# A change to a kernel

A Trainium2 kernel in raw Bass. Each change is traced through the code before it is run; then its result is given, and at the end why.

## The inputs

From the reference program:

~~~python
D_MODEL = 1024
BATCH = 1
SEQ = 1024
DEPTH = 2
DEC_BATCH = 8
DEC_SEQ = 16
PAST_LEN = 128
CHUNK = 64
N_MIXERS = 2
N_A = (DEPTH + 1) // 2
N_B = DEPTH // 2
H_A = 4
DK = D_MODEL // (2 * H_A)
DV = D_MODEL // H_A
QK_W = H_A * DK
V_W = H_A * DV
A_PROJ = 2 * QK_W + 2 * V_W + 2 * H_A
GATE_CAP = 15.0
F_BIAS = 3.0
MLP_CHUNK = 128
G_B = 4
MLP_INNER = 2 * D_MODEL
DG = MLP_INNER // G_B
D_FF = -(-8 * D_MODEL // (3 * 256)) * 256
EPS = 1e-6
kernel_name = 'hybrid_mlstm_chunkmlp_stream_step'
_drawn_inputs = setup_inputs
def setup_inputs(seed: int = 0) -> dict:
    key = jax.random.key(seed)
    ks = jax.random.split(key, 24)
    f32 = jnp.float32
    nrm = lambda k, s, sc: jax.random.normal(k, s, f32) * sc
    a_b_gate = jnp.concatenate([
        nrm(ks[8], (N_A, H_A), 0.1),
        F_BIAS + nrm(ks[9], (N_A, H_A), 0.5)], axis=-1)
    return {
        'x_prompt': nrm(ks[0], (BATCH, SEQ, D_MODEL), 1.0),
        'x_sample': nrm(ks[1], (DEC_BATCH, DEC_SEQ, D_MODEL), 1.0),
        'state_C': nrm(ks[2], (DEC_BATCH, N_A, H_A, DV, DK), 0.1),
        'state_n': nrm(ks[3], (DEC_BATCH, N_A, H_A, DK), 0.5),
        'state_m': nrm(ks[4], (DEC_BATCH, N_A, H_A), 0.5),
        'g_mix': 1.0 + nrm(ks[5], (DEPTH, D_MODEL), 0.02),
        'g_ffn': 1.0 + nrm(ks[6], (DEPTH, D_MODEL), 0.02),
        'g_final': 1.0 + nrm(ks[7], (D_MODEL,), 0.02),
        'a_w_in': nrm(ks[10], (N_A, D_MODEL, A_PROJ), D_MODEL ** -0.5),
        'a_b_gate': a_b_gate,
        'a_g_out': 1.0 + nrm(ks[11], (N_A, V_W), 0.02),
        'a_w_out': nrm(ks[12], (N_A, V_W, D_MODEL), V_W ** -0.5),
        'b_w_in': nrm(ks[13], (N_B, D_MODEL, 2 * MLP_INNER), D_MODEL ** -0.5),
        'b_g_v': 1.0 + nrm(ks[14], (N_B, MLP_INNER), 0.02),
        'b_w_s': nrm(ks[15], (N_B, G_B, MLP_CHUNK, MLP_CHUNK), MLP_CHUNK ** -0.5),
        'b_b_s': 1.0 + nrm(ks[16], (N_B, G_B, MLP_CHUNK), 0.02),
        'b_w_out': nrm(ks[17], (N_B, MLP_INNER, D_MODEL), MLP_INNER ** -0.5),
        'f_w_gu': nrm(ks[18], (DEPTH, D_MODEL, 2 * D_FF), D_MODEL ** -0.5),
        'f_w_down': nrm(ks[19], (DEPTH, D_FF, D_MODEL), D_FF ** -0.5),
    }
def setup_inputs(seed=0):
    import zlib
    import numpy as np
    out = dict(_drawn_inputs(seed))
    spreads = {}
    factors = {'g_ffn': 2.974, 'g_final': 2.865, 'a_g_out': 4.658, 'b_g_v': 2.786, 'b_b_s': 5.418}
    for name, (base, spread) in spreads.items():
        noise = np.random.default_rng([zlib.crc32(name.encode()), seed]).standard_normal(out[name].shape)
        drawn = base * np.exp(spread * noise) if base else spread * noise
        out[name] = __import__('jax').numpy.asarray(drawn.astype(out[name].dtype))
    for name, factor in factors.items():
        out[name] = (out[name] * factor).astype(out[name].dtype)
    return out
~~~

## The kernel

This version passes the check below. Parts that the changes do not touch are left out, as marked.

~~~python
from contextlib import ExitStack
import concourse.bass as bass
import concourse.mybir as mybir
from concourse.alu_op_type import AluOpType as ALU
ACT = mybir.ActivationFunctionType
F32 = mybir.dt.float32
F32R = mybir.dt.float32r
P = 128
D = 1024
KD = D // P
SEQ = 1024
DEC_B, DEC_S = 8, 16
NT = (SEQ + DEC_B * DEC_S) // P
NP = SEQ // P
TOK = NT * P
NG = 3
TG = TOK // NG
TPG = NT // NG
H, DK, DV = 4, 128, 256
QK_W, V_W = H * DK, H * DV
# ... lines 21 to 24 left out
G_B = 4
FPG = NF // G_B
# ... lines 27 to 34 stand in the diff
class WeightPhase:
    def __init__(self, before, iterations, slots, back):
# ... lines 37 to 40 left out
    def count(self, i, u, add=0):
        return i * self.n + (self.base + u + add)
# ... lines 43 to 47 left out
W_GATES = WeightPhase(None, 1, [1], [5])
W_HEADS = WeightPhase(W_GATES, H, [2, 0, 1, 2, 0, 2, 1, 0], [3, 2, 3, 3, 3, 2, 4, 3])
# ... lines 50 to 52 left out
W_BV = WeightPhase(W_HEADS, 1, [2 - u % 3 for u in range(2 * V_GROUPS)], [3] * (2 * V_GROUPS))
W_BU = WeightPhase(W_BV, NF // 4, [1, 0, 2, 0], [3, 2, 3, 2])
W_BO = WeightPhase(W_BU, KD // 2, [1, 2, 0, 2], [3, 2, 3, 2])
# ... lines 56 to 61 stand in the diff
def block_of(h, q):
    return ((X_B11, X_B12), (X_B21, X_B22))[h][q % 2]
# ... lines 64 to 76 left out
W_TENSORS = [[2, 1, 0], [1, 0, 2]]
def first_bank(c, q):
# ... lines 79 to 84 stand in the diff
    return step(i, N_POS, POS_LAYER * layer + pos + 1 - (N_POS - N_POS0 if type(i) is not int or i > 0 else 0))
def product(layer, i, kind, s):
# ... lines 87 to 97 left out
U_FREES = [n for n, (u, g) in enumerate(U_PIECES) if g == 0]
U_FREES_LAST = [0, 3, 6, 11]
SPLITS_AFTER = {8: 4, 9: 4, 10: 4, 11: 36}
def u_pieces(i):
    return (U_PIECES_LAST, U_FREES_LAST) if type(i) is int and i == NF // 4 - 1 else (U_PIECES, U_FREES)
def splits_after(n):
# ... lines 104 to 109 stand in the diff
def lo_done(n, g, k):
    return hi_done(n, g, k)
LATE = 2 * TPG
# ... lines 113 to 118 left out
def ticket(name, k=0):
    return [t for t, x in enumerate(TICKETS) if x == name][k]
# ... lines 121 to 126 left out
def build(nc, x_prompt, x_sample, state_C, state_n, state_m, g_mix, g_ffn, g_final,
# ... lines 128 to 131 left out
    with ctx:
# ... lines 133 to 136 left out
        xT = sb("xT", [P, KD, TOK])
# ... lines 138 to 141 left out
        ones = sb("ones", [P, P])
        gains = sb("gains", [P, G_ALL])
# ... lines 144 to 177 left out
        with ExitStack() as part:
            rstd_a = sb("rstd_a", [P, TOK], F32, part)
# ... lines 180 to 182 left out
        with ExitStack() as part:
# ... lines 184 to 189 left out
            dmat = pa("dmat", [P, NT, P])
# ... lines 191 to 205 left out
            pack = pa("pack", [P, H, NQ, NT])
# ... lines 207 to 230 left out
        aT = qw
# ... lines 232 to 258 left out
        ps = [ctx.enter_context(nc.psum_tensor(f"ps{b}", [P, 512], F32)) for b in range(8)]
        def bank(b, n=TG):
            return ps[b % 8][:, 0:n]
# ... lines 262 to 265 left out
        xt_pe, xt_dve, xt_act = sem("xt_pe"), sem("xt_dve"), sem("xt_act")
        gains_turned, gains_ready = sem("gains_turned"), sem("gains_ready")
        gt_rms, a_oscaled = sem("gt_rms"), sem("a_oscaled")
        raw_loaded = [sem("raw_loaded0"), sem("raw_loaded1")]
        hi_split, split, used = sem("hi_split"), sem("units_split"), sem("units_used")
# ... lines 271 to 282 left out
        n_full, n_hi, n_lo = sem("n_full"), sem("n_hi"), sem("n_lo")
# ... lines 284 to 286 left out
        gt_mm, gt_act, gt_scaled, gt_tr, gate_pe, gate_dve, gate_act = (
            sem(x) for x in ("gt_mm", "gt_act", "gt_scaled", "gt_tr", "gate_pe", "gate_dve", "gate_act"))
        a_mm, a_evac, a_sig, v_mm = sem("a_mm"), sem("a_evac"), sem("a_sig"), sem("v_mm")
        x_squared, x_root, row_inverse, row_diag = (
            sem(x) for x in ("x_squared", "x_root", "row_inverse", "row_diag"))
        row_mm, row_ready = sem("row_mm"), sem("row_ready")
# ... lines 293 to 323 left out
        def tok(t, g):
            return t[..., g * TG:(g + 1) * TG]
# ... lines 326 to 331 left out
        def left(layer, t, pos):
            half = pos % 2
# ... lines 334 to 343 left out
        def _(sp):
            def load(phase, i, u, src, width=P):
                ahead = phase.count(i, u, -1)
                if type(ahead) is not int or ahead > 0:
                    sp.wait_ge(split, ahead)
# ... lines 349 to 375 left out
            def head(h):
                def load_vo(u):
                    at = 2 * QK_W + (u % 2) * P + (V_W if u >= 4 else 0)
                    load(W_HEADS, h, u, a_in[:, :, bass.ds(h * DV + at, P)])
                for u, col in enumerate((h * DK, h * DK + QK_W)):
                    if u > 0 or type(h) is not int:
                        load(W_HEADS, h, u, a_in[:, :, bass.ds(col, P)])
                for u in (2, 3):
                    sp.wait_ge(split, W_HEADS.count(h, u, -1))
                    half = a_in[:, KH * (u - 2):KH * (u - 1), bass.ds(h * DV + 2 * QK_W, DV)]
                    sp.dma_start(wide(w_raw[W_HEADS.raw(u)]), half).then_inc(raw_loaded[W_HEADS.raw(u)], 16)
                load_vo(4)
                if type(h) is int:
                    sp.wait_ge(gate_act, 3)
                    for k in range(2):
                        sp.dma_start(row_kept[2 * k:2 * k + 2].rearrange("h q (c p) -> (h q c) p", p=P),
                                     aT[0:2 * NQ * NT, k * P:(k + 1) * P])\
                            .then_inc(rows_kept, 16)
                    sp.wait_ge(rows_kept, 32)
                    sp.wait_ge(gate_dve, 6)
                else:
                    sp.wait_ge(t_pe, h * NTICK)
                sp.dma_start(m_row, row_kept[bass.ds(h, 1), Q_M, :].to_broadcast([P, TOK])).then_inc(m_back, 16)
                sp.dma_start(qw[:, :], row_kept[bass.ds(h, 1), Q_WI, :].to_broadcast([P, TOK])).then_inc(wi_back, 16)
                if type(h) is int:
                    sp.dma_start(m_prompt[0], m_out[0:1, 0, :]).then_inc(stored, 16)
                    sp.dma_start(m_sample[:, 0, :], m_out[0:P:DEC_S, 1, :]).then_inc(stored, 16)
                else:
                    sp.wait_ge(c_stored, h * (16 * 5) + 1)
                for j in range(2):
                    sp.dma_start(c_nat[:, j, :, :], c_in[bass.ds(h, 1), j].rearrange("o v b d -> (o v) b d"))\
                        .then_inc(c_loaded, 16)
                sp.dma_start(n_nat[:, :], n_in[bass.ds(h, 1)].rearrange("o b d -> (o b) d")).then_inc(n_loaded, 16)
                load_vo(5)
                for u in range(6, 8):
                    load(W_HEADS, h, u, a_out[bass.ds(h * 2 + (u - 6), 1)].rearrange("o p n -> (o p) n"))
                sp.wait_ge(t_act, h * N_ACT + taken(ticket("cfin")))
                sp.dma_start(C_prompt[0, 0].rearrange("h (j v) d -> h v j d", j=2)[bass.ds(h, 1)]
                             .rearrange("o v j d -> (o v) j d"), c_out[:, 0:2, :]).then_inc(c_stored, 16)
                sp.dma_start(n_prompt[0, 0].rearrange("h (d o) -> h d o", o=1)[bass.ds(h, 1)]
                             .rearrange("a d o -> (a d) o"), c_out[:, 2, 0:1]).then_inc(c_stored, 16)
                sp.wait_ge(t_dve, h * N_DVE + taken(ticket("un")))
                for j in range(2):
                    sp.dma_start(c_to[bass.ds(h, 1), j].rearrange("o v b d -> (o v) b d"), c_nat[:, j, :, :])\
                        .then_inc(c_stored, 16)
                sp.dma_start(n_to[bass.ds(h, 1)].rearrange("o b d -> (o b) d"), n_nat[:, :]).then_inc(c_stored, 16)
# ... lines 422 to 424 left out
            def ffn(layer, before):
# ... lines 426 to 433 left out
                for c in range(2):
                    sp.wait_ge(split, before.end - c)
# ... lines 436 to 458 left out
            for u in range(2 * V_GROUPS):
                sp.wait_ge(split, W_BV.count(0, u, -1))
# ... lines 461 to 514 left out
        def _(pool):
# ... lines 516 to 557 left out
            def split_unit(phase, i, u, slot_free=None):
                r, s = phase.raw(u), phase.slots[u]
                if slot_free is None:
                    pool.wait_ge(used, phase.count(i, u, 1 + FREE_UNITS - phase.back[u]))
                else:
                    pool.wait_ge(*slot_free)
                pool.wait_ge(raw_loaded[r], phase.loads(i, u) * 16)
                nc.gpsimd.tensor_tensor(w_hi[s][:, :, :], w_raw[r][:, :, :],
                                        ones[:, :].unsqueeze(1).to_broadcast([P, KD, P]), ALU.mult)\
                    .then_inc(hi_split, 1)
                pool.wait_ge(hi_split, phase.count(i, u, 1))
                nc.gpsimd.tensor_tensor(w_lo[s][:, :, :], w_raw[r][:, :, :], w_hi[s][:, :, :].bitcast(F32),
                                        ALU.subtract).then_inc(split, 1)
            r, s = W_GATES.raw(0), W_GATES.slots[0]
            pool.wait_ge(raw_loaded[r], 16)
            nc.gpsimd.tensor_tensor(w_hi[s][:, :, 0:2 * H], w_raw[r][:, :, 0:2 * H],
                                    ones[:, 0:2 * H].unsqueeze(1).to_broadcast([P, KD, 2 * H]), ALU.mult)\
                .then_inc(hi_split, 1)
# ... lines 576 to 582 stand in the diff
                def lower(i, pos, src):
                    pool.wait_ge(left_hi, prepared(layer, i, pos))
# ... lines 585 to 590 left out
                with pool.Fori(0, N_FFN - 1) as i:
# ... lines 592 to 635 left out
        def _(pe):
# ... lines 637 to 650 left out
            def unit_piece(phase, u, g, b, norm=None, frees=None):
                def ready(k):
                    pe.wait_ge(n_lo, lo_done(norm, g, k))
                return passes(bank(b), phase.slots[u], range(KD), lambda k: tok(xn_hi[:, k, :], g),
                              lambda k: tok(xn_lo[:, k, :], g), True, True, g == 0 if frees is None else frees,
                              None if norm is None else ready)
            def sum_all(n, g, b=7):
                pe.wait_ge(summed, NG * (n - 1) + g + 1)
                pe.matmul(bank(b - g), ones[:, :], tok(rstd_b[:, :], g), start=True, stop=True).then_inc(r_sum, 1)
            def row_sums(n, b=6):
                for c in range(NT):
                    pe.wait_ge(summed, NG * (n - 1) + c // TPG + 1)
                    ins = pe.matmul(bank(b, NT)[:, c:c + 1], (rstd_b if n == 2 else rstd_f)[:, c * P:(c + 1) * P], ones[:, 0:1],
                                    start=True, stop=True)
                ins.then_inc(y_sum, 1)
            def gate_piece(g):
                for k in range(KD):
                    pe.wait_ge(n_lo, lo_done(0, g, k))
                    for m, (w, x) in enumerate(((w_hi, xn_hi), (w_hi, xn_lo), (w_lo, xn_hi))):
                        ins = pe.matmul(bank(GATE_BANKS[g])[0:2 * H, :], w[W_GATES.slots[0]][:, k, 0:2 * H],
                                        tok(x[:, k, :], g), start=(k == 0 and m == 0), stop=(k == KD - 1 and m == 2))
# ... lines 672 to 683 stand in the diff
                    pe.wait_ge(gains_ready, 1)
# ... lines 685 to 707 stand in the diff
                return ps[b][:, at:at + H * NT].rearrange("p (h c) -> p h c", h=H)
            def gates_turn():
                pe.wait_ge(gt_scaled, 1)
                for c in range(NT):
                    ins = pe.transpose(ps[6][:, c * 8:(c + 1) * 8], gT[0:2 * H, c * P:(c + 1) * P],
                                       ident[0:2 * H, 0:2 * H])
                ins.then_inc(gt_tr, 1)
            def gates_sums():
                pe.wait_ge(gate_dve, 1)
                for col, whole, own in ((0, tri, tri_s), (64, ones, blk)):
                    for c0, c1, m in ((0, NP, whole), (NP, NT, own)):
                        ins = pe.matmul(by_head(7, col)[:, :, c0:c1], m[:, :], lf[:, :, c0:c1], start=True, stop=True)
                ins.then_inc(gate_pe, 1)
            def gates_max():
                pe.wait_ge(gate_dve, 2)
                pe.transpose(ps[6][0:H * NT, 0:P], small[:, 2, :, :].rearrange("p h c -> p (h c)"), ident[:, :])\
                    .then_inc(gate_pe, 1)
            def gates_max_back():
                pe.wait_ge(gate_dve, 3)
                pe.transpose(ps[6][:, P:P + H * NT], aT[0:H * NT, P:2 * P], ident[0:H * NT, 0:H * NT])\
                    .then_inc(gate_pe, 1)
            def gates_last():
                pe.wait_ge(gate_dve, 4)
                for c0, c1, m in ((0, NP, last), (NP, NT, blk_last)):
                    ins = pe.matmul(by_head(6, 2 * P)[:, :, c0:c1], m[:, :], cm[:, :, c0:c1], start=True, stop=True)
                ins.then_inc(gate_pe, 1)
            def gates_decay():
                pe.wait_ge(gate_dve, 5)
                pe.matmul(ps[6][:, 0:H * DEC_B], ones[:, :], dmat[:, 0, 0:H * DEC_B], start=True, stop=True)
                pe.matmul(ps[6][0:DEC_B, P:P + H], b_first[:, :], pack[:, :, Q_DECAY, NP], start=True, stop=True)\
                    .then_inc(gate_pe, 1)
                rows = pack[:, :, :, :].rearrange("p h q c -> p (h q c)")
                n = 2 * NQ * NT
# ... lines 741 to 755 stand in the diff
                    pe.wait_ge(a_evac, h * 6 + 3 + n + 1)
                    if n == 2:
                        pe.wait_ge(a_ktok, h * 3 + 1)
                    for c in range(TPG):
                        ins = pe.transpose(bank(6 + n % 2)[:, c * P:(c + 1) * P], tok(kT[:, :], n)[:, c * P:(c + 1) * P],
                                           ident[:, :])
                    ins.then_inc(a_tr, 1)
                def v_half(c, half, begins):
                    u, b = 2 + half, HEAD_V_BANK[c]
                    if half == 0:
# ... lines 766 to 769 left out
                    for k in range(KH):
                        kk = KH * half + k
                        for m, (x, w) in enumerate(((xn_hi, w_hi), (xn_lo, w_hi), (xn_hi, w_lo))):
                            ins = pe.matmul(bank(b, DV), x[:, kk, c * P:(c + 1) * P],
                                            wide(w[W_HEADS.slots[u]])[:, k, :], start=(kk == 0 and m == 0),
# ... lines 775 to 777 left out
                    if half == 1:
                        ins.then_inc(v_mm, 1)
# ... lines 780 to 813 stand in the diff
                            pe.wait_ge(t_act, h * N_ACT + taken(t - 8))
                        else:
                            pe.wait_ge(t_dve, h * N_DVE + taken(t - 8))
                    elif t < HEAD_O_BANK:
                        pe.wait_ge(a_vtok, h * NT + NP - 2 + t + 1)
                    elif t < HEAD_O_BANK + NG:
# ... lines 820 to 822 left out
                for g in range(NG):
                    t = ticket("s", g)
                    wait_bank(t)
                    for c in range(g * TPG, (g + 1) * TPG):
                        ins = pe.matmul(bank(t)[:, (c % TPG) * P:(c % TPG + 1) * P], kT[:, c * P:(c + 1) * P],
# ... lines 828 to 848 left out
                for j in range(2):
                    for half in range(2):
                        t = ticket("us", 2 * j + half)
                        wait_bank(t)
                        pe.matmul(ps[t % 8][:, :], v_tok[:, NP, j * P:(j + 1) * P],
                                  k_blk[:, 4 * half:4 * half + 4, :], start=True, stop=True).then_inc(t_pe, 1)
# ... lines 855 to 878 left out
                pe.wait_ge(split, W_HEADS.count(h, 5, 1))
                def o_piece(g):
                    t = ticket("o", g)
                    wait_bank(t)
                    unit_piece(W_HEADS, 5, g, t).then_inc(t_pe, 1)
# ... lines 884 to 898 left out
                pe.wait_ge(split, W_HEADS.count(h, 7, 1))
# ... lines 900 to 915 left out
            def ffn(layer, n, bank_free):
# ... lines 917 to 936 left out
                def sum_first(g):
                    pe.wait_ge(summed, NG * (n - 1) + g + 1)
                    pe.matmul(bank(7 - g), ones[:, :], tok(rstd_f[:, :], g), start=True, stop=True).then_inc(r_sum, 1)
                def down(i, first):
                    for g in range(NG):
                        if g == 0:
                            pe.wait_ge(hl, step(i, 8, 7 if first else 5))
                        elif g == 1:
                            pe.wait_ge(hl, step(i, 8, 8))
                        for j in range(KD):
# ... lines 947 to 952 left out
                            elif first:
                                c, h = C_OF[m % 4]
                                pe.wait_ge(hf, FIRST_UP.index((c, m // 4 * 2 + h)) + 1)
# ... lines 956 to 975 left out
                for c, q in FIRST_UP:
                    pe.wait_ge(gs, FIRST_GATE.index((c, q)) + 1)
# ... lines 978 to 1000 left out
            def v_half(group, tiles_, h):
                u = 2 * group + h
                pe.wait_ge(split, W_BV.count(0, u, 1))
                for c in tiles_:
                    if h == 0:
                        b = V_BANK[c]
                        if c == NT - 1:
                            pe.wait_ge(bv_gelu, NT * group + V_BANK.index(b) + 1)
# ... lines 1009 to 1016 left out
                    for k in range(KH):
                        kk = KH * h + k
                        if group == 0:
                            pe.wait_ge(n_lo, lo_done(2, c // TPG, kk))
# ... lines 1021 to 1042 left out
            def u_piece(i, n):
                order, frees = u_pieces(i)
                u, g = order[n]
                if g == 0:
                    pe.wait_ge(split, W_BU.count(i, u, 1))
                pe.wait_ge(bu_gate, i * 12 + (n + 1))
                unit_piece(W_BU, u, g, n % 6, None, n in frees).then_inc(bu_mm, 1)
# ... lines 1050 to 1060 left out
            for c in range(NT):
                if c in LN_ACT:
                    pe.wait_ge(ln_act, LN_ACT.index(c) + 1)
                else:
                    pe.wait_ge(ln_dve, LN_DVE.index(c) + 1)
# ... lines 1066 to 1084 left out
            with pe.Fori(0, KD // 2) as i:
                for u in range(4):
                    j, a = u // 2, u % 2
                    pe.wait_ge(split, W_BO.count(i, u, 1))
                    for g in range(NG):
                        def ready(k):
                            pe.wait_ge(ps_lo, P_ORDER.index((g, KD * a + k)) + 1)
# ... lines 1092 to 1116 left out
            for c in range(NT):
                for half in range(2):
# ... lines 1119 to 1121 left out
                    else:
                        pe.wait_ge(yt_act if half else yt_dve, (t - 6) // 2 + 1)
                    pe.wait_ge(n_full, KD * (c // TPG + 1))
# ... lines 1125 to 1131 left out
        def _(act):
            def norm(n, gain, added):
                for g, k in BY_GROUP:
                    added(g, k)
                    out, says = (xn_hi, n_hi) if n < 4 else (x_gain, n_full)
                    act.activation(tok(out[:, k, :], g), tok(xT[:, k, :], g), ACT.Copy,
                                   scale=gains[:, gain + k:gain + k + 1]).then_inc(says, 1)
                    if k == KD - 1:
                        act.activation(sq_late[:, g, :, :], tok(xT[:, :, :], g), ACT.Square).then_inc(squared, 1)
# ... lines 1141 to 1145 left out
            def row_squares(c):
                act.wait_ge(x_loaded[c // TPG], 16 * TPG)
# ... lines 1148 to 1163 stand in the diff
                act.wait_ge(xt_dve, TPG * (g + 1))
                act.wait_ge(xt_act, TPG * (g + 1))
# ... lines 1166 to 1178 stand in the diff
                    act.wait_ge(small_loaded, 32)
                    act.activation(g_bias[:, :], g_bias[:, :], ACT.Copy, scale=1.0 / CAP).then_inc(act_step, 1)
                    act.wait_ge(act_step, 1)
                act.activation(tok(gT[0:2 * H, :], g), bank(GATE_BANKS[g])[0:2 * H, :], ACT.Tanh, bias=g_bias[:, :],
                               scale=1.0 / CAP).then_inc(gt_act, 1)
            act.wait_ge(gt_scaled, 2)
# ... lines 1185 to 1201 stand in the diff
                for c in range(NT):
                    if c == 0 or c == NP:
                        act.wait_ge(a_dargs, h * 2 + (1 if c < NP else 2))
                    act.activation(dmat[:, c, :], dmat[:, c, :], ACT.Exp, bias=cur[:, Q_A, c:c + 1], scale=-1.0)\
                        .then_inc(a_exp, 1)
                for k in range(4):
                    t = ticket("ctr", k)
                    act.wait_ge(t_pe, h * NTICK + t + 1)
                    act.activation(c_smp[:, 2 * k:2 * k + 2, 0:DV],
                                   ps[t % 8][:, :].rearrange("p (b v) -> p b v", b=2), ACT.Copy).then_inc(t_act, 1)
                t = ticket("nt")
                act.wait_ge(t_pe, h * NTICK + t + 1)
                act.activation(c_smp[:, :, DV], ps[t % 8][:, 0:DEC_B], ACT.Copy).then_inc(t_act, 1)
# ... lines 1215 to 1217 left out
                act.activation(c_out[:, 2, 0:1], state[:, NP, DV:DV + 1], ACT.Copy).then_inc(act_step, 1)
                act.wait_ge(t_pe, h * NTICK + t + 1)
                act.activation(c_out[:, 0:2, :], ps[t % 8][:, 0:DV].rearrange("p (j v) -> p j v", j=2), ACT.Copy)\
# ... lines 1221 to 1230 left out
                act.activation(nstat[:, 3, :], nstat[:, 2, :], ACT.Sqrt).then_inc(a_sqrt, 1)
                for g in range(NG):
# ... lines 1233 to 1238 stand in the diff
                    act.activation(left(layer, w_hi, pos), src, ACT.Copy).then_inc(left_hi, 1)
                def round_first(pos, *slot_free):
                    c, half = (pos // 2 % 2, pos % 2) if pos < 8 else (pos % 2, pos // 2 % 2)
                    act.wait_ge(f_loaded[c], 16 * (3 * N_FFN * layer + pos // 4 + 1))
                    round_left(0, pos, raw_half(c, half), *slot_free)
                def block_hi(q):
                    for k in range(KD):
                        added(LAST_GROUP[q], k)
                        act.activation(xs_hi[:, q // 2, block_of(k // KH, q), k % KH, :], quart(xT[:, k, :], q),
                                       ACT.Copy, scale=gains[:, gain + k:gain + k + 1]).then_inc(x_his, 1)
                def squares(g):
                    act.activation(sq_ffn[g], tok(xT[:, :, :], g), ACT.Square).then_inc(squared, 1)
                def sum_hi(s, x, *ready):
                    act.wait_ge(*ready)
                    act.activation(xs_hi[:, s, x, :, :], xs_lo32[:, s, x, :, :], ACT.Copy)\
# ... lines 1254 to 1287 left out
                def keep_p1(i, kind):
                    for s in range(2):
# ... lines 1290 to 1293 left out
                        act.activation(piece_of(hg_hi32, s, 0), bank(4 * s, QT), ACT.Copy).then_inc(p1_kept, 1)
# ... lines 1295 to 1342 left out
                for s in range(2):
                    act.wait_ge(x_diff, 2 * layer + s + 1)
                    for k in range(KH):
                        t1 = xs_lo32[:, s, X_T1, k, :]
                        act.activation(t1, t1, ACT.Copy, scale=gains[:, gain + k:gain + k + 1]).then_inc(x_t1, 1)
# ... lines 1348 to 1374 left out
            def gelu_v(group, at, n):
                act.wait_ge(bv_mm, at * NT + (n + 1) if type(at) is not int else NT * at + n + 1)
# ... lines 1377 to 1435 left out
            def late_squares(g, ks):
                act.activation(sq_late[:, g, ks, :], tok(xT[:, ks, :], g), ACT.Square).then_inc(squared, 1)
            for g, k in BY_GROUP:
                finished_group(g, k)
                act.activation(tok(x_gain[:, k, :], g), tok(xT[:, k, :], g), ACT.Copy,
                               scale=gains[:, G_FINAL + k:G_FINAL + k + 1]).then_inc(n_full, 1)
# ... lines 1442 to 1460 left out
        def _(dve):
# ... lines 1462 to 1474 left out
            def add_late(g, part):
# ... lines 1476 to 1479 left out
                elif part == 1:
# ... lines 1481 to 1483 left out
            def lower(n, gain, g, k):
                dve.wait_ge(n_hi, hi_done(n, g, k))
                dve.scalar_tensor_tensor(tok(xn_lo[:, k, :], g), tok(xT[:, k, :], g), gains[:, gain + k:gain + k + 1],
                                         tok(xn_hi[:, k, :], g).bitcast(F32), ALU.mult, ALU.subtract).then_inc(n_lo, 1)
            def block_lo(layer, gain, q, k):
                at = (slice(None), q // 2, block_of(k // KH, q), k % KH, slice(None))
# ... lines 1490 to 1505 stand in the diff
            for _ in range(8):
# ... lines 1507 to 1516 stand in the diff
            dve.tensor_tensor(dmat[:, :, :], ident[:, :].unsqueeze(1).to_broadcast([P, NT, P]),
                              r_v[:, :].unsqueeze(2).to_broadcast([P, NT, P]), ALU.mult).then_inc(row_diag, 1)
            def times_rms(out, b, g):
                return dve.tensor_tensor(out, bank(b), tok(rstd_a[:, :], g), ALU.mult)
            def q_evac(h, g):
                dve.wait_ge(a_mm, h * 9 + g + 1)
                dve.scalar_tensor_tensor(tok(qT[:, :], g), bank(g), float(DK) ** -0.5, tok(rstd_a[:, :], g),
                                         ALU.mult, ALU.mult).then_inc(a_evac, 1)
            def k_evac(h, g):
                dve.wait_ge(a_mm, h * 9 + 3 + g + 1)
                times_rms(tok(kT[:, :], g), 3 + g, g).then_inc(a_evac, 1)
            lf, tmp, a, cm = (small[:, k, :, :] for k in range(4))
            bt, mp, mt, mn = (small[:, k, :, :] for k in range(4, 8))
# ... lines 1530 to 1536 stand in the diff
            dve.wait_ge(gt_tr, 1)
            link(dve.tensor_copy(gtok[:, :, :].rearrange("p c g -> p (c g)"), ps[6][:, 0:NT * 2 * H]))
            ig = gtok[:, :, 0:H].rearrange("p c h -> p h c")
            fg = gtok[:, :, H:2 * H].rearrange("p c h -> p h c")
            link(dve.tensor_scalar(lf, fg, -1.0, None, ALU.mult))
# ... lines 1542 to 1562 stand in the diff
            link(dve.tensor_copy(cml, ps[6][:, 2 * P:2 * P + H * NT].rearrange("p (h c) -> p h c", h=H)))
            link(dve.memset(mp[:, :, 0:1], 0.0))
# ... lines 1565 to 1571 left out
            link(dve.tensor_tensor(pack[:, :, Q_M, :], mp, cm, ALU.max))
            dve.tensor_copy(pack[:, :, Q_A, :], a)
            dve.tensor_copy(m_out[:, 0, :], mn[:, :, NP - 1])
            link(dve.tensor_copy(m_out[:, 1, :], mn[:, :, NP]))
            dve.tensor_tensor(pack[:, :, Q_WI, :], mp, pack[:, :, Q_M, :], ALU.subtract)
# ... lines 1577 to 1579 left out
            dve.tensor_tensor(pack[:, :, Q_DECAY, :], mp, ml, ALU.subtract).then_inc(gt_scaled, 1)
            dve.wait_ge(gate_act, 2)
            dve.tensor_tensor(dmat[:, 0, 0:H * DEC_B].rearrange("p (h b) -> p h b", h=H),
                              b_first[:, :].unsqueeze(1).to_broadcast([P, H, DEC_B]),
                              pack[:, :, Q_DECAY, NP].unsqueeze(2).to_broadcast([P, H, DEC_B]), ALU.mult)\
                .then_inc(gate_dve, 1)
            dve.wait_ge(gate_pe, 5)
# ... lines 1587 to 1590 left out
            dve.memset(v_tok[:, :, DV:DV + 1], 1.0).then_inc(gate_dve, 1)
            dve.wait_ge(gate_dve, 6)
# ... lines 1593 to 1595 left out
            def head(h):
# ... lines 1597 to 1628 left out
                for g in range(NG):
                    dve.wait_ge(a_mm, h * 9 + 6 + g + 1)
# ... lines 1631 to 1635 left out
                dve.tensor_tensor(dmat[:, NP, :], rows[:, NP, :], tri_s[:, :], ALU.add).then_inc(a_dargs, 1)
                dve.wait_ge(wi_back, h * 16 + 16)
                hlink(dve.tensor_tensor(qw[:, :], qT[:, :], qw[:, :], ALU.mult))
                for g in range(NG):
                    t = ticket("s", g)
                    dve.wait_ge(t_pe, h * NTICK + t + 1)
                    dve.wait_ge(a_exp, h * NT + TPG * (g + 1))
# ... lines 1643 to 1685 left out
                for g in range(NG):
                    part = num[:, g * TPG:(g + 1) * TPG, 0:DV]
                    dve.tensor_tensor(part, part, std.unsqueeze(2)[:, g * TPG:(g + 1) * TPG, :]
                                      .to_broadcast([P, TPG, DV]), ALU.mult).then_inc(a_fac, 1)
# ... lines 1690 to 1954 left out
            for c in range(NT):
# ... lines 1956 to 1961 left out
                if c >= 7:
                    dve.wait_ge(mx_act, 2 * TPG * (c - 6))
                    dve.wait_ge(mx_dve, 2 * TPG * (c - 6))
# ... lines 1965 to 1981 left out
            for n in range(12):
                gate_u(NF // 4 - 1, n)
                for g, f in splits_after(n):
                    dve.wait_ge(ps_hi, P_ORDER.index((g, f)) + 1)
# ... lines 1986 to 2034 left out
~~~

## The check

Each version is built for the chip and then run in the instruction-level simulator with its race detector on. The run must end, and the outputs must be finite and agree with the reference within bounds. A version can fail by a data race, a semaphore race, a deadlock, NaN or inf, wrong values, a read of memory that it has not written, or a refusal by the build. The simulator fills memory that was never written with NaN and refuses most reads of bytes that still belong to an earlier tile.

## Change 1, to the kernel above

~~~diff
--- before.py
+++ after.py
@@ -27,8 +27,10 @@
 D_FF = 2816
 EPS = 1e-6
 BIG = 1e30
-GATE_BANKS = [3, 4, 5]
-ROW_BANKS = [2, 6, 7]
+IN_BANK = list(range(8)) + [0, 1, 2, 3] + [4, 6, 7, 3, 1, 2]
+GATE_BANKS = [5, 3, 4]
+ROW_PARTS = [(5, 384, 8, 1), (6, 0, 0, 3), (6, 384, 6, 1), (7, 0, 3, 3), (7, 384, 7, 1)]
+ROWS_READY = [2, 4, 5]
 FREE_UNITS = 5
 G_OUT, G_MIX, G_FFN, G_FINAL, G_V, G_ALL = 0, KD, 3 * KD, 5 * KD, 6 * KD, 6 * KD + NF
 Q_A, Q_M, Q_WI, Q_EMT, Q_WS, Q_DECAY, NQ = 0, 1, 2, 3, 4, 5, 6
@@ -56,6 +58,7 @@
 V_ROUNDS = [range(0, 5), range(5, NT)]
 V_BANK = [0, 1, 2, 3, 4, 5, 6, 7, 4]
 VW = 2 * P
+GATE_STEPS = [(0, 0, 2), (0, 0, 3), (0, 0, 4), (0, 1, 0), (1, 0, 7)]
 KH = KD // 2
 QT = TOK // 4
 X_B11, X_T2, X_T1, X_T3, X_B21, X_B22, X_B12, X_T4, N_X = 0, 1, 2, 3, 4, 5, 6, 6, 7
@@ -79,6 +82,8 @@
     return 4 * (q // 2) + C_OF.index((c, q % 2))
 def finished(s, o):
     return FINALS.index((s, o)) + 1
+def in_before(b, t=18):
+    return max(n for n in range(t) if IN_BANK[n] == b)
 def step(i, each, add):
     return i * each + (add if type(i) is int else each + add)
 def prepared(layer, i, pos):
@@ -104,6 +109,7 @@
     done = sum(v for k, v in SPLITS_AFTER.items() if k < n)
     return P_ORDER[done:done + SPLITS_AFTER.get(n, 0)]
 LAST_K = KD - 1
+TURN_WITH = [(2, 3, 4), (3, 4, 6)]
 PLAIN_NORMS = [0, 2]
 def hi_done(n, g, k):
     return KD * NG * PLAIN_NORMS.index(n) + BY_GROUP.index((g, k)) + 1
@@ -576,7 +582,9 @@
             pool.wait_ge(hi_split, 1)
             nc.gpsimd.tensor_tensor(w_lo[s][:, :, 0:2 * H], w_raw[r][:, :, 0:2 * H],
                                     w_hi[s][:, :, 0:2 * H].bitcast(F32), ALU.subtract).then_inc(split, 1)
-            with pool.Fori(0, H) as h:
+            for u in range(8):
+                split_unit(W_HEADS, 0, u, (n_lo, KD * NG) if u == 1 else None)
+            with pool.Fori(1, H) as h:
                 for u in range(8):
                     split_unit(W_HEADS, h, u)
             def ffn(layer):
@@ -672,12 +680,23 @@
                         if g == 0 and k == 0 and m == 0:
                             ins.then_inc(used, 1)
                 ins.then_inc(gt_mm, 1)
+            def turned_in(b, t=2 * NT):
+                n = in_before(b, t)
+                pe.wait_ge(xt_act if n % 2 else xt_dve, n // 2 + 1)
+            def first_query(g):
+                pe.wait_ge(split, W_HEADS.count(0, 0, 1))
+                turned_in(g)
+                unit_piece(W_HEADS, 0, g, g, None, g == NG - 1).then_inc(a_mm, 1)
             pe.wait_ge(const_ok, 1)
             for c in range(NT):
                 if c == TPG:
                     pe.wait_ge(rows_loaded, 16 * 5)
                     pe.transpose(ps[6][:, 0:G_ALL], gain_rows[:, :], ident[0:G_ALL, 0:G_ALL])\
                         .then_inc(gains_turned, 1)
+                if c == 2 * TPG:
+                    pe.wait_ge(split, 1)
+                    turned_in(GATE_BANKS[0], 2 * c)
+                    gate_piece(0)
                 if c % TPG == 0:
                     pe.wait_ge(x_loaded[c // TPG], 16 * TPG)
                 if c == TPG:
@@ -685,23 +704,24 @@
                 for half in range(2):
                     t = 2 * c + half
                     if t >= 8:
-                        pe.wait_ge(xt_act if half else xt_dve, (t - 8) // 2 + 1)
+                        turned_in(IN_BANK[t], t)
                     for k in range(4):
-                        ins = pe.transpose(ps[t % 8][:, k * P:(k + 1) * P],
+                        ins = pe.transpose(ps[IN_BANK[t]][:, k * P:(k + 1) * P],
                                            x_in[:, c, (4 * half + k) * P:(4 * half + k + 1) * P], ident[:, :])
                     ins.then_inc(xt_pe, 1)
-                if c == 2 * TPG - 1:
-                    pe.wait_ge(split, 1)
-                    pe.wait_ge(xt_act, c + 1)
-                    gate_piece(0)
-            pe.wait_ge(xt_dve, NT)
-            pe.wait_ge(xt_act, NT)
-            for g in (1, 2):
-                gate_piece(g)
+            first_query(0)
+            turned_in(GATE_BANKS[1])
+            gate_piece(1)
+            first_query(1)
+            turned_in(GATE_BANKS[2])
+            gate_piece(2)
             pe.wait_ge(row_diag, 1)
-            for g in range(NG):
-                pe.matmul(bank(ROW_BANKS[g]), ones[:, :], tok(dmat[:, :, :].rearrange("p c t -> p (c t)"), g),
-                          start=True, stop=True).then_inc(row_mm, 1)
+            for b, at, c, count in ROW_PARTS:
+                if b != GATE_BANKS[0]:
+                    turned_in(b)
+                ins = pe.matmul(ps[b][:, at:at + count * P], ones[:, :], dmat[:, c:c + count, :], start=True, stop=True)
+                if at:
+                    ins.then_inc(row_mm, 1)
             lf = small[:, 0, :, :]
             cm = small[:, 3, :, :]
             def by_head(b, at):
@@ -741,15 +761,6 @@
                 for k in range(2):
                     ins = pe.transpose(ps[7][0:n, k * P:(k + 1) * P], rows[:, k * n:(k + 1) * n], ident[:, :])
                 ins.then_inc(gate_pe, 1)
-            def between(n):
-                if n == 1:
-                    gates_turn()
-                elif n == 3:
-                    gates_sums()
-                elif n == 4:
-                    gates_max()
-                elif n == 5:
-                    gates_max_back()
             def head(h):
                 first = type(h) is int
                 def turn(n):
@@ -780,34 +791,38 @@
                 for u in range(2):
                     pe.wait_ge(split, W_HEADS.count(h, u, 1))
                     for g in range(NG):
-                        if first and u == 0 and g == 2:
-                            pe.wait_ge(row_ready, NG)
+                        if first and u == 0:
+                            if g == 2:
+                                first_query(g)
+                            continue
                         pe.wait_ge(wd_add, h * 24 + (3 * u + g + 1))
+                        if first:
+                            pe.wait_ge(gt_act, GATE_BANKS.index(3 * u + g) + 1)
                         unit_piece(W_HEADS, u, g, 3 * u + g).then_inc(a_mm, 1)
-                        if first:
-                            between(3 * u + g)
+                        if first and g == 0:
+                            gates_turn()
+                gate_steps = (gates_sums, gates_max, gates_max_back, gates_last, gates_decay)
                 for rnd, tiles_ in enumerate(V_ROUNDS):
                     for half in range(2):
                         if rnd == 0:
                             pe.wait_ge(split, W_HEADS.count(h, 2 + half, 1))
                         for c in tiles_:
                             v_half(c, half, rnd == half and c == tiles_[0])
-                            if rnd == 0 and half == 0:
-                                if first and c == 0:
-                                    gates_last()
-                                elif first and c == 4:
-                                    gates_decay()
-                                elif not first and c % 2 == 0:
-                                    turn(c // 2)
-                            elif first and rnd == 0 and 1 <= c <= 3:
-                                if c == 1:
-                                    pe.wait_ge(gate_dve, 6)
-                                    pe.wait_ge(gate_act, 3)
-                                turn(c - 1)
+                            if first:
+                                if (rnd, half, c) in GATE_STEPS:
+                                    gate_steps[GATE_STEPS.index((rnd, half, c))]()
+                            elif rnd == 0 and half == 0 and c % 2 == 0:
+                                turn(c // 2)
+                if first:
+                    pe.wait_ge(gate_dve, 6)
+                    pe.wait_ge(gate_act, 3)
+                    turn(0)
                 pe.wait_ge(split, W_HEADS.count(h, 4, 1))
                 for g in range(NG):
                     pe.wait_ge(a_vtok, h * NT + (HEAD_O_BANK + g + 1))
                     unit_piece(W_HEADS, 4, g, HEAD_O_BANK + g).then_inc(a_mm, 1)
+                    if first and g < 2:
+                        turn(g + 1)
                 def wait_bank(t):
                     if t >= 8:
                         if TICKETS[t - 8] in BY_ACT:
@@ -1148,16 +1163,15 @@
                 if c >= 2:
                     act.wait_ge(x_squared, c - 1)
                 act.activation(sq_junk[c % 2], x_in[:, c, :], ACT.Square, accum_out=r_v[:, c:c + 1]).then_inc(x_squared, 1)
-            for g, ahead, after in ((0, (0, 1), ()), (1, (), (2, 3, 4)), (2, (), (5, 6))):
-                for c in ahead:
-                    row_squares(c)
+            for g in range(NG):
+                if g == 0:
+                    row_squares(0)
+                    row_squares(1)
                 for c in range(g * TPG, (g + 1) * TPG):
                     act.wait_ge(xt_pe, 2 * c + 2)
                     act.activation(xT[:, 4:8, c * P:(c + 1) * P],
-                                   ps[(2 * c + 1) % 8][:, :].rearrange("p (k t) -> p k t", k=4), ACT.Copy)\
+                                   ps[IN_BANK[2 * c + 1]][:, :].rearrange("p (k t) -> p k t", k=4), ACT.Copy)\
                         .then_inc(xt_act, 1)
-                for c in after:
-                    row_squares(c)
                 if g == 0:
                     act.wait_ge(const_ok, 1)
                     act.wait_ge(gains_ready, 1)
@@ -1166,13 +1180,14 @@
                 for k in range(KD):
                     act.activation(tok(xn_hi[:, k, :], g), tok(xT[:, k, :], g), ACT.Copy,
                                    scale=gains[:, G_MIX + k:G_MIX + k + 1]).then_inc(n_hi, 1)
-            row_squares(7)
-            row_squares(8)
+            for c in range(2, NT):
+                row_squares(c)
             act.wait_ge(x_squared, NT)
             act.activation(r_v[:, :], r_v[:, :], ACT.Sqrt, bias=eps_t[:, :], scale=1.0 / D).then_inc(x_root, 1)
-            for g in range(NG):
-                act.wait_ge(row_mm, g + 1)
-                act.activation(tok(rstd_a[:, :], g), bank(ROW_BANKS[g]), ACT.Copy).then_inc(row_ready, 1)
+            for n, (b, at, c, count) in enumerate(ROW_PARTS):
+                act.wait_ge(row_mm, b - 4)
+                act.activation(rstd_a[:, c * P:(c + count) * P], ps[b][:, at:at + count * P], ACT.Copy)\
+                    .then_inc(row_ready, 1)
             for g in range(NG):
                 act.wait_ge(gt_rms, g + 1)
                 if g == 0:
@@ -1185,17 +1200,23 @@
             act.activation(small[:, 1, :, :], small[:, 1, :, :], ACT.Exp, scale=-1.0).then_inc(act_step, 1)
             act.wait_ge(act_step, 2)
             act.activation(small[:, 1, :, :], small[:, 1, :, :], ACT.Ln, bias=ones[:, 0:1]).then_inc(gate_act, 1)
-            act.wait_ge(gt_scaled, 3)
-            act.activation(pack[:, :, Q_WI:NQ, :], pack[:, :, Q_WI:NQ, :], ACT.Exp).then_inc(gate_act, 1)
-            act.wait_ge(gate_pe, 6)
-            act.activation(aT[0:2 * NQ * NT, 0:2 * P], ps[7][0:2 * NQ * NT, 0:2 * P], ACT.Copy).then_inc(gate_act, 1)
+            def gates_exp():
+                act.wait_ge(gt_scaled, 3)
+                act.activation(pack[:, :, Q_WI:NQ, :], pack[:, :, Q_WI:NQ, :], ACT.Exp).then_inc(gate_act, 1)
+            def gates_turned_back():
+                act.wait_ge(gate_pe, 6)
+                act.activation(aT[0:2 * NQ * NT, 0:2 * P], ps[7][0:2 * NQ * NT, 0:2 * P], ACT.Copy).then_inc(gate_act, 1)
             act.wait_ge(row_inverse, 1)
             act.drain().then_inc(c_stored, 1)
-            with act.Fori(0, H) as h:
+            def head(h):
                 for c in range(NT):
                     act.wait_ge(v_mm, h * NT + (c + 1))
                     act.activation(v_tok[:, c, 0:DV], bank(HEAD_V_BANK[c], DV), ACT.Copy, scale=r_v[:, c:c + 1])\
                         .then_inc(a_vtok, 1)
+                    if type(h) is int and c == 4:
+                        gates_exp()
+                    if type(h) is int and c == 6:
+                        gates_turned_back()
                 for g in range(NG):
                     act.wait_ge(a_oscaled, h * 6 + g + 1)
                     act.activation(tok(sig_o[:, 0, :], g), bank(HEAD_O_BANK + g), ACT.Sigmoid).then_inc(a_sig, 1)
@@ -1233,6 +1254,9 @@
                     t = ticket("o", g)
                     act.wait_ge(a_oscaled, h * 6 + 3 + g + 1)
                     act.activation(tok(sig_o[:, 1, :], g), bank(t), ACT.Sigmoid).then_inc(t_act, 1)
+            head(0)
+            with act.Fori(1, H) as h:
+                head(h)
             def ffn(layer, n, gain, added, free):
                 def round_left(i, pos, src, *slot_free):
                     act.wait_ge(*slot_free)
@@ -1490,16 +1514,10 @@
                 dve.wait_ge(x_his, 40 * layer + KD * q + k + 1)
                 dve.scalar_tensor_tensor(xs_lo[at], quart(xT[:, k, :], q), gains[:, gain + k:gain + k + 1],
                                          xs_hi[at].bitcast(F32), ALU.mult, ALU.subtract).then_inc(x_los, 1)
-            def turned(g):
-                for c in range(g * TPG, (g + 1) * TPG):
-                    dve.wait_ge(xt_pe, 2 * c + 1)
-                    dve.tensor_copy(xT[:, 0:4, c * P:(c + 1) * P],
-                                    ps[(2 * c) % 8][:, :].rearrange("p (k t) -> p k t", k=4)).then_inc(xt_dve, 1)
-                if g == 0:
-                    dve.wait_ge(gains_turned, 1)
-                    dve.tensor_copy(gains[:, :], ps[6][:, 0:G_ALL]).then_inc(gains_ready, 1)
-                    dve.wait_ge(gains_ready, 1)
-                dve.wait_ge(xt_dve, TPG * (g + 1))
+            def turned(c):
+                dve.wait_ge(xt_pe, 2 * c + 1)
+                dve.tensor_copy(xT[:, 0:4, c * P:(c + 1) * P],
+                                ps[IN_BANK[2 * c]][:, :].rearrange("p (k t) -> p k t", k=4)).then_inc(xt_dve, 1)
             for _ in range(6):
                 dve.drain().then_inc(wd_add, 1)
                 dve.drain().then_inc(bo_add, 1)
@@ -1507,10 +1525,17 @@
                 dve.drain().then_inc(d_add[0], 1)
                 dve.drain().then_inc(d_add[1], 1)
             dve.drain().then_inc(a_fac, 1)
+            for c in range(TPG):
+                turned(c)
+            dve.wait_ge(gains_turned, 1)
+            dve.tensor_copy(gains[:, :], ps[6][:, 0:G_ALL]).then_inc(gains_ready, 1)
+            dve.wait_ge(gains_ready, 1)
             for g in range(NG):
-                turned(g)
+                dve.wait_ge(xt_dve, TPG * (g + 1))
                 for k in range(KD):
                     lower(0, G_MIX, g, k)
+                    if g < NG - 1 and k in TURN_WITH[g]:
+                        turned(TPG * (g + 1) + TURN_WITH[g].index(k))
             dve.wait_ge(x_root, 1)
             dve.reciprocal(r_v[:, :], r_v[:, :]).then_inc(row_inverse, 1)
             dve.wait_ge(row_inverse, 1)
@@ -1530,7 +1555,7 @@
             for g in range(NG):
                 piece = bank(GATE_BANKS[g])[0:2 * H, :]
                 dve.wait_ge(gt_mm, g + 1)
-                dve.wait_ge(row_ready, g + 1)
+                dve.wait_ge(row_ready, ROWS_READY[g])
                 dve.tensor_tensor(piece, piece, tok(rstd_a[0:2 * H, :], g), ALU.mult).then_inc(gt_rms, 1)
             dve.wait_ge(gt_act, NG)
             dve.tensor_scalar(gT[0:2 * H, :], gT[0:2 * H, :], CAP, None, ALU.mult).then_inc(gt_scaled, 1)
@@ -1542,21 +1567,21 @@
             dve.tensor_tensor(tmp, lf, fg, ALU.max).then_inc(gt_scaled, 1)
             for g in range(NG):
                 q_evac(0, g)
+            k_evac(0, 0)
+            k_evac(0, 1)
             dve.wait_ge(gate_act, 1)
             link(dve.tensor_scalar(lf, fg, 0.0, None, ALU.min))
             dve.tensor_tensor(lf, lf, tmp, ALU.subtract).then_inc(gate_dve, 1)
+            k_evac(0, 2)
             dve.wait_ge(gate_pe, 1)
             link(dve.tensor_copy(bt, ps[7][:, 0:H * NT].rearrange("p (h c) -> p h c", h=H)))
             dve.tensor_tensor(a, ig, bt, ALU.subtract).then_inc(gate_dve, 1)
-            k_evac(0, 0)
             dve.wait_ge(gate_pe, 2)
             link(dve.tensor_copy(aT[0:H * NT, 0:P], ps[6][0:H * NT, 0:P]))
             dve.tensor_tensor_scan(aT[0:H * NT, P:2 * P], reset[:, :], aT[0:H * NT, 0:P], -BIG, ALU.min, ALU.max)\
                 .then_inc(gate_dve, 1)
-            k_evac(0, 1)
             dve.wait_ge(gate_pe, 3)
             dve.tensor_copy(cm, ps[6][:, P:P + H * NT].rearrange("p (h c) -> p h c", h=H)).then_inc(gate_dve, 1)
-            k_evac(0, 2)
             dve.wait_ge(gate_pe, 4)
             bl, cml = tmp, lf
             link(dve.tensor_copy(bl, ps[7][:, 64:64 + H * NT].rearrange("p (h c) -> p h c", h=H)))
~~~

### Trace

1. Hunks in order.
- Constants: `IN_BANK` (18 entries) replaces `t % 8`. `GATE_BANKS` becomes [5,3,4], and `ROW_PARTS`/`ROWS_READY` replace `ROW_BANKS`. `GATE_STEPS`, `in_before` and `TURN_WITH` are new.
- Pool: head 0 is peeled, and unit 1 waits on `n_lo` instead of `used`.
- PE entry: `turned_in`, `first_query`, a moved `gate_piece(0)`, and row matmuls in five parts on banks 5, 6, 7.
- PE head: `between` is removed, gate steps sit among the V tiles, and `turn` moves later.
- ACT: `row_squares(2..6)` move later, five row copies replace three, head 0 is peeled, and two gate steps move into it.
- DVE: `turned` runs per tile inside the lowering loop, `ROWS_READY` is used, and `k_evac` moves.

2. Entry banks, run by hand. For t=0..7 the banks are 0..7.
- t=8..11 use banks 0,1,2,3 after n=0,1,2,3, so the waits are `xt_dve`≥1, `xt_act`≥1, `xt_dve`≥2, `xt_act`≥2.
- t=12 uses bank 4 (n=4, dve 3). t=13 uses bank 6 (n=6, dve 4). t=14 uses bank 7 (n=7, act 4).
- t=15 uses bank 3 (n=11, act 6). t=16 uses bank 1 (n=9, act 5). t=17 uses bank 2 (n=10, dve 6).

Even t is read by DVE and odd t by ACT, so `n % 2` names the true reader and `n // 2 + 1` its count. The gains transpose in bank 6 is followed by `pe.wait_ge(gains_ready, 1)` before t=6.

3. Can the DVE interleave deadlock? DVE turns tiles 0..2, then the gains, then lowers group 0.
- Tiles 3,4,5 follow k=2,3,4. ACT needs `xt_dve`≥3 for group 0 (met) and ≥6 for group 1, met after k=4 without group 1.
- PE stops at c=6 for `gate_piece(0)`, which needs all of group 0's `n_lo`. That needs only t≤11, issued earlier.
- Group 1 turns tiles 6,7,8 after k=3,4,6, and PE has released t=12..17 by then. ACT's `xt_dve`≥9 follows.

Each lowering reads `xT` halves from both engines. Its own half is covered by `xt_dve`≥3(g+1), and ACT's half by `n_hi`, which ACT raises only after its `xt_act` wait. No cycle.

4. Gate and query banks.
- `gate_piece(0)` in bank 5: n=5 below t=12, `xt_act`≥3.
- `first_query(0)` in bank 0: n=8, dve 5. Its operands for group 0 are covered by `gate_piece(0)`'s `n_lo` waits on the same queue.
- `gate_piece(1)` in bank 3: n=15, act 8. `first_query(1)` in bank 1: n=16, dve 9. `gate_piece(2)` in bank 4: n=12, dve 7. `first_query(2)` in bank 2: n=17, act 9.

`a_mm` still rises 1,2,3 in g order, which `q_evac` expects.

5. Is the gate slot released too early, since units now interleave? The gate unit raises `used` at its first matmul. Query unit 0 raises it with `g == NG - 1`, after `gate_piece(2)`. If `used` marks the beginning of a unit, the next unit's beginning marks the gates as finished, and the third query piece is indeed after them. `passes` is left out. Moving the release later cannot free anything earlier.

6. Row parts. Incrementing parts are those with `at` nonzero: bank 5 gives 1, bank 6 gives 2 after both writes, bank 7 gives 3. ACT waits `b - 4`: 1,2,2,3,3, so it never reads a bank PE is still filling.
- Bank 5 columns 384..511 do not overlap the gates' 0..383. The Trainium skill's PSUM page says `first_mm` clears bits, not data, over the bank; the gate sum was already complete.
- Group 0 (tiles 0..2) is part 1, so count 2. Group 1 (3..5) is part 3, count 4. Group 2 (6,7,8) is parts 2,4,0, count 5. `ROWS_READY` agrees.
- Count 2 also means ACT has left bank 5 before DVE scales it. Banks 6 and 7 wait act 7 (n=13) and dve 8 (n=14).
- `dmat[:, c:c + count, :]` against a flat output has the shape used by `k_blk` in the same kernel.

7. K banks 3,4,5 wait `gt_act` ≥2,3,1, the Tanh that last reads each. `gates_turn` writes bank 6 after `gt_scaled`≥1, which DVE raises after `row_ready`≥5, so ACT's reads of banks 6 and 7 are over.

8. Gate chain through the V tiles.
- DVE does queries 0..2 and keys 0,1, waits `gate_act`≥1, raises `gate_dve` 1, then key 2 (`a_mm`≥6, already issued by PE).
- Sums, max and max back at (0,0,2),(0,0,3),(0,0,4) need `gate_dve` 1,2,3. `gates_last` at (0,1,0) needs 4.
- ACT evacuates tiles 0..4 (`v_mm`≤5), then `gates_exp` needs `gt_scaled`≥3, which needs `gate_pe`≥4. All are issued.
- PE's (1,0,7) `gates_decay` needs `gate_dve`≥5, which needs `gate_act`≥2. Satisfied without `v_mm` 6.
- ACT's tile 6 then needs `v_mm` 7, issued after decay, and `gates_turned_back` finds `gate_pe` 6.

No cycle. The printed waits for tiles 6+t at bank t and 3+g at the O banks point to V tiles in banks 0..5, leaving 6 and 7 to the gates; `HEAD_V_BANK` itself is left out.

9. Late `turn`. `turn(0)` follows `gate_dve`≥6 and `gate_act`≥3, which end DVE's use of bank 6 and ACT's of bank 7. `turn(1)` and `turn(2)` follow O pieces 0 and 1; `turn(2)` waits `a_ktok`≥1, produced from `turn(0)`. SP blocks on `gate_act`≥3 only after loading unit 4, and V needs units 2 and 3. The chain progresses.

10. Unit 1 into slot 0. The removed wait followed PE's row matmuls, so all nine squares were finished. The new `n_lo`≥24 can pass while ACT still runs `row_squares(2..8)`, which read `x_in` and write `sq_junk`. Does slot 0 share bytes with either? Both declarations are left out. On printed lines slot 0 has no earlier user: gates take slot 1 and query takes slot 2. The raw wait stays. No conflict is shown.

11. ACT head 0 now writes `v_tok[:, c, 0:DV]` before the DVE memset of column `DV`. The columns are disjoint. `r_v` is ready by `row_inverse`≥1. `aT` is `qw`, and SP refills `qw` only after `rows_kept`≥32 and `gate_dve`≥6. Peeling keeps counters at h*N with h=0.

12. Forecast: every printed bank handoff and count closes. The riskiest new access is the bank 5 row part beside the gate sum, closed by `ROWS_READY[0] = 2`. The residue is the unprinted placement of slot 0, `sq_junk` and `v_tok`, which would show as a race. A pass is expected.

Verdict before the run: it passes the check (chance of passing: 69 in 100).

### Result

The version passed the check.

## Why change 1 passed

A near version failed with a data race:

~~~text
PsumBankConflict: PSUM bank conflict (core 0): Activation READ(ps6) and the earlier PE WRITE(ps6) both use PSUM bank 6, partitions 0-31, and nothing orders them: the earlier instruction is PE instruction #196 and engine Activation is only synchronized with PE instructions through #194.
Prior Instruction I-1510 :  PE Matmult wait:S[xt_act]>=7 out=[dt.float32@ps6_set+384:[[512, 128], [1, 128]]] in=[dt.float32@dmat_set+768:[[1152, 128], [1, 128]], dt.float32@ones_set:[[128, 128], [1, 128]]] start_tensor_calc=True stop_tensor_calc=True tile_size=(128, 128) tile_position=(0, 0)  update:S[row_mm]++1
[cut]
~~~

From that version to this one (the hunks that bear on the fault; 3 others are left out):

~~~diff
--- before.py
+++ after.py
@@ -30,5 +30,6 @@
 IN_BANK = list(range(8)) + [0, 1, 2, 3] + [4, 6, 7, 3, 1, 2]
 GATE_BANKS = [5, 3, 4]
-ROW_PARTS = [(6, 0, 0, 3), (7, 0, 3, 3), (6, 384, 6, 1), (7, 384, 7, 1), (5, 384, 8, 1)]
+ROW_PARTS = [(5, 384, 8, 1), (6, 0, 0, 3), (6, 384, 6, 1), (7, 0, 3, 3), (7, 384, 7, 1)]
+ROWS_READY = [2, 4, 5]
 FREE_UNITS = 5
 G_OUT, G_MIX, G_FFN, G_FINAL, G_V, G_ALL = 0, KD, 3 * KD, 5 * KD, 6 * KD, 6 * KD + NF
@@ -719,6 +720,7 @@
                 if b != GATE_BANKS[0]:
                     turned_in(b)
-                pe.matmul(ps[b][:, at:at + count * P], ones[:, :], dmat[:, c:c + count, :], start=True, stop=True)\
-                    .then_inc(row_mm, 1)
+                ins = pe.matmul(ps[b][:, at:at + count * P], ones[:, :], dmat[:, c:c + count, :], start=True, stop=True)
+                if at:
+                    ins.then_inc(row_mm, 1)
             lf = small[:, 0, :, :]
             cm = small[:, 3, :, :]
@@ -1184,5 +1186,5 @@
             act.activation(r_v[:, :], r_v[:, :], ACT.Sqrt, bias=eps_t[:, :], scale=1.0 / D).then_inc(x_root, 1)
             for n, (b, at, c, count) in enumerate(ROW_PARTS):
-                act.wait_ge(row_mm, n + 1)
+                act.wait_ge(row_mm, b - 4)
                 act.activation(rstd_a[:, c * P:(c + count) * P], ps[b][:, at:at + count * P], ACT.Copy)\
                     .then_inc(row_ready, 1)
@@ -1545,5 +1556,5 @@
                 piece = bank(GATE_BANKS[g])[0:2 * H, :]
                 dve.wait_ge(gt_mm, g + 1)
-                dve.wait_ge(row_ready, g + 1 if g < NG - 1 else len(ROW_PARTS))
+                dve.wait_ge(row_ready, ROWS_READY[g])
                 dve.tensor_tensor(piece, piece, tok(rstd_a[0:2 * H, :], g), ALU.mult).then_inc(gt_rms, 1)
             dve.wait_ge(gt_act, NG)
~~~

The easiest place to break was the row handoff, where two matmuls share each of banks 6 and 7 and Activation copies both results out. The near version ordered `ROW_PARTS` as 6, 7, 6, 7, 5, raised `row_mm` per part and waited `n + 1`. At `row_mm` 1 Activation could read bank 6 while PE still had `(6, 384, 6, 1)` to write. The message shows that write: `ps6_set+384`, `dmat_set+768` (tile 6), `update:S[row_mm]++1`. It is PE #196, and Activation is synchronized only through #194, which is likely the first bank 6 part; the reader is then likely the copy of columns 0 to 383.

Disjoint columns do not help: by the message and the skill page on PSUM, the unit is the bank with its 32-partition quadrant.

Here the parts are grouped by bank, only `if at:` increments, and `act.wait_ge(row_mm, b - 4)` asks for 1, 2, 2, 3, 3, so both writes to a bank precede its first read. `ROWS_READY[0] = 2` likewise puts DVE's scaling of bank 5 after its row part. The near version let DVE start at `row_ready` 1, with the bank 5 part last; that hazard is not run.

On a chip. No chip run of this version is shown, and a pass in the simulator leaves that open.

The trace in hindsight. The forecast was right. Step 6 decided it: it recounted the waits as 1, 2, 2, 3, 3 and concluded that Activation "never reads a bank PE is still filling", the condition the near version broke. Step 12 ranked bank 5 highest, while the near run failed at bank 6; step 6 closes both. 

Steps 5, 8, 9 and 10 rested partly on left-out lines: `passes`, `HEAD_V_BANK`, the producer of `a_ktok`, the starting count of `used`, and the placement of slot 0 and `sq_junk`. In the simulator the pass settles the doubts over the early slot 0 write, the gate banks among the V tiles and the late `turn`.

To carry over. When a row of results is split into parts that share PSUM banks, check that the reader's wait covers the last PE write to that bank, not merely the write of the columns it reads, or that the later write waits for the read.
